# A change to a kernel

A Trainium2 kernel in raw Bass. Each change is traced through the code before it is run; then its result is given, and at the end why.

## The inputs

From the reference program:

~~~python
D_MODEL = 1024
BATCH = 1
SEQ = 1024
DEPTH = 1
A_HEADS = 4
A_QK_DIM = 64
A_WIDTH = A_HEADS * 2 * A_QK_DIM
Q_BLOCK = 128
N_BUCKETS = 32
MAX_DISTANCE = 128
B_HEADS = 4
B_HEAD_DIM = 64
B_WIDTH = B_HEADS * B_HEAD_DIM
B_DECAY_LORA = 64
B_AAA_LORA = 64
B_GATE_LORA = 128
B_LNX_EPS = 64e-5
C_GROUPS = 4
C_GROUP_DIM = 64
C_WIDTH = C_GROUPS * C_GROUP_DIM
CHUNK = 128
A_COLS = 3 * A_WIDTH
B_COLS = 3 * B_WIDTH + B_DECAY_LORA + B_AAA_LORA + B_GATE_LORA
C_COLS = 2 * C_WIDTH
IN_COLS = A_COLS + B_COLS + C_COLS
MIX_WIDTH = A_WIDTH + B_WIDTH + C_WIDTH
N_EXPERTS = 64
TOP_K = 8
N_GROUPS = 8
TOPK_GROUPS = 4
EXPERTS_PER_GROUP = N_EXPERTS // N_GROUPS
D_EXPERT = 256
D_SHARED = 256
ROUTED_SCALE = 2.5
EXPERT_BLOCK = 256
RMS_EPS = 1e-6
kernel_name = 'hybrid_diffattn_rwkv7_gmlp_moe_block'
~~~

The reference program's inputs, by name, type and shape:

~~~text
x: float32 [1, 1024, 1024]
c: float32 [1, 1024]
w_ada: float32 [1, 1024, 6144]
b_ada: float32 [1, 6144]
norm_pre_mix: float32 [1, 1024]
norm_post_mix: float32 [1, 1024]
norm_pre_ffn: float32 [1, 1024]
norm_post_ffn: float32 [1, 1024]
w_in: float32 [1, 1024, 3072]
w_out: float32 [1, 1024, 1024]
rel_bias_table: float32 [32, 4]
diff_lambda: float32 [1, 4, 64]
diff_subln: float32 [1, 128]
rwkv_mu: float32 [1, 1024]
rwkv_w0: float32 [1, 256]
rwkv_w2: float32 [1, 64, 256]
rwkv_a0: float32 [1, 256]
rwkv_a2: float32 [1, 64, 256]
rwkv_g2: float32 [1, 128, 256]
rwkv_k_k: float32 [1, 256]
rwkv_k_a: float32 [1, 256]
rwkv_r_k: float32 [1, 4, 64]
rwkv_lnx_g: float32 [1, 256]
rwkv_lnx_b: float32 [1, 256]
gmlp_ln_g: float32 [1, 256]
gmlp_ln_b: float32 [1, 256]
gmlp_w_s: float32 [1, 4, 128, 128]
gmlp_b_s: float32 [1, 4, 128]
router_w: float32 [1, 1024, 64]
router_bias: float32 [1, 64]
exp_w1: float32 [1, 64, 1024, 256]
exp_w3: float32 [1, 64, 1024, 256]
exp_w2: float32 [1, 64, 256, 1024]
shared_w1: float32 [1, 1024, 256]
shared_w3: float32 [1, 1024, 256]
shared_w2: float32 [1, 256, 1024]
~~~

## The kernel

This version passes the check below. Parts that the changes do not touch are left out, as marked.

~~~python
import concourse.bass as bass
from concourse import mybir
from contextlib import ExitStack
import math
import numpy as np
F32 = mybir.dt.float32
F32R = mybir.dt.float32r
ALU = mybir.AluOpType
ACT = mybir.ActivationFunctionType
AX = mybir.AxisListType
P = 128
D = 1024
S = 1024
NT = S // P
KC = D // P
BANK = 512
# ... lines 17 to 33 left out
        self.eng, self.sem, self.n = eng, sem, 0
# ... lines 35 to 42 left out
def project(nc, io, dr, keep):
# ... lines 44 to 50 left out
    with ExitStack() as ctx:
        sb = lambda n, s, dt=F32: ctx.enter_context(nc.sbuf_tensor(n, s, dt))
        spent = keep["spent"]
        def sem(n):
            spent.append(ctx.enter_context(nc.semaphore(n)))
            return spent[-1]
        hT = [sb(f"hT_{n}", [P, KC, S], F32R) for n in ("high", "low")]
# ... lines 58 to 72 left out
        bank = [ctx.enter_context(nc.psum_tensor(f"pbank{n}", [P, BANK], F32)) for n in range(8)]
# ... lines 74 to 81 left out
        ident, upper, eps = keep["ident"], keep["upper"], keep["eps"]
# ... lines 83 to 112 left out
        pieces = [slice(2 * i, 2 * i + 2) for i in range(4)]
        block = ctx.enter_context(nc.Block())
        @block.sync
        def _(sp):
            rows = lambda name: io[name][0].rearrange("(n p) -> n p", p=P)
            for at, name, n in ((0, "b_ada", 48), (48, "norm_pre_mix", 8), (56, "norm_post_mix", 8), (64, "norm_pre_ffn", 8),
                                (72, "norm_post_ffn", 8), (80, "c", 8)):
                sp.dma_start(stack[at:at + n, :], rows(name)).then_inc(stack_in, 16)
# ... lines 121 to 125 left out
            def load_group(g):
                for i, k in enumerate(pieces):
                    sp.dma_start(w_raw[g % 2][:, k, :], w_view[:, k, COLS[g]:COLS[g] + BANK]).then_inc(w_in[g % 2][i], 16)
# ... lines 129 to 136 left out
            def store_pb(u):
                sp.wait_ge(proj_read, u + 1)
                g, t = u // UNITS, u % UNITS
                sp.dma_start(dr["pb"][t * P + 1:(t + 1) * P + 1, (g - PB0) * BANK:(g - PB0 + 1) * BANK], pb[u % 2][:]).then_inc(pb_out[u % 2], 16)
# ... lines 141 to 170 left out
            sp.dma_start(mix_mu[:], io["rwkv_mu"][0:1, :].partition_broadcast(P)).then_inc(mu_in, 16)
# ... lines 172 to 176 left out
            sp.dma_start(dr["rows"][0, HALF:].rearrange("(n p) -> n p", p=P), modT[:]).then_inc(rows_out, 16)
# ... lines 178 to 200 left out
        def _(act):
# ... lines 202 to 205 left out
            def split(g, i):
                act.wait_ge(w_in[g % 2][i], g // 2 * 16 + 16)
                act.copy(w_high[g % 2][:, pieces[i], :], w_raw[g % 2][:, pieces[i], :]).then_inc(high_done, 1)
            for b in range(2):
# ... lines 210 to 215 left out
                for k in range(KC):
# ... lines 217 to 220 left out
                    act.activation(hT[0][:, k, b * BANK:(b + 1) * BANK], at[:], ACT.Identity, scale=col, bias=add).then_inc(hT_high, 1)
# ... lines 222 to 227 left out
            def evacuate(u):
# ... lines 229 to 231 left out
                if g == Z:
                    act.copy(z[:, n, :], src[:]).then_inc(proj_read, 1)
                elif g in (PB0, PB1):
                    if u >= PB0 * UNITS + 2:
                        act.wait_ge(pb_out[u % 2], 16 * ((u - PB0 * UNITS) // 2))
                    act.copy(pb[u % 2][:], src[:]).then_inc(proj_read, 1)
                elif g == V:
                    act.copy(keep["v"][:, n, :], src[:]).then_inc(proj_read, 1)
                else:
# ... lines 241 to 247 left out
                    else:
                        act.copy(dst, src[:]).then_inc(proj_read, 1)
# ... lines 250 to 266 left out
        def _(dve):
# ... lines 268 to 299 left out
            def low(g, i):
                dve.wait_ge(high_done, g * 4 + i + 1)
                tt(w_low[g % 2][:, pieces[i], :], w_raw[g % 2][:, pieces[i], :], w_high[g % 2][:, pieces[i], :], ALU.subtract).then_inc(low_done, 1)
            for b in range(2):
                if b:
                    normalize_x(b)
                for k in range(KC):
# ... lines 307 to 314 left out
                    tt(hT[1][:, k, s], whole, hT[0][:, k, s], ALU.subtract).then_inc(hT_low, 1)
# ... lines 316 to 373 left out
            def bias_of(h):
                dve.wait_ge(bias_mm, h + 1)
                step.then(dve.tensor_copy(st[:, 0:1], ps_s[:, 0:1]))
                ts(bias_rows[:, h, :], ps_s[:, 0:3 * P], st[:, 0:1], None, ALU.subtract).then_inc(bias_rows_ready, 1)
# ... lines 378 to 403 left out
        def _(pe):
            mm = pe.matmul
            pe.wait_ge(stack_in, 16 * 6)
            pe.transpose(ps_m[:, 0:88], stack[:], ident[0:88, 0:88]).then_inc(stack_T, 1)
# ... lines 408 to 425 left out
            PASSES = ((0, 0), (0, 1), (1, 0))
            for u in range(6 * UNITS):
# ... lines 428 to 469 left out
                if u == 5 * UNITS + 3:
                    pe.wait_ge(mod_ready, 2)
                    pe.transpose(ps_m[0:4 * KC, P:2 * P], mod[:], ident[:]).then_inc(mod_T, 1)
# ... lines 473 to 483 left out
def attend(nc, io, dr, keep):
    with ExitStack() as ctx:
        sb = lambda n, s: ctx.enter_context(nc.sbuf_tensor(n, s, F32))
        cleared, keep["spent"] = keep["spent"], []
        spent = keep["spent"]
        def sem(n):
            spent.append(ctx.enter_context(nc.semaphore(n)))
            return spent[-1]
        ident, qT, kT, v, bias = keep["ident"], keep["qT"], keep["kT"], keep["v"], keep["bias"]
# ... lines 493 to 496 left out
        aT = [sb(f"attnT{b}", [P, (NT, NT // 2)[b], P]) for b in range(2)]
# ... lines 498 to 521 left out
        def _(sp):
            sp.dma_start(lp[:], io["diff_lambda"].rearrange("l a b -> l (a b)").partition_broadcast(P)).then_inc(consts_in, 16)
            sp.dma_start(gain[:], io["diff_subln"][0:1, :].partition_broadcast(P)).then_inc(consts_in, 16)
# ... lines 525 to 534 left out
        def _(act):
# ... lines 536 to 546 left out
            def copy_half(i, x):
# ... lines 548 to 551 left out
                act.copy(aT[i % 2][:, a:z, :], ps_t[:, 0:(z - a) * P].rearrange("p (a n) -> p a n", n=P)).then_inc(t_read, 1)
# ... lines 553 to 659 left out
SUB = P // 2
# ... lines 661 to 674 left out
def rwkv_constants(nc, io, dr, keep, sp):
    pr = lambda n: io[n][0:1, :].partition_broadcast(P)
    k = keep["rwkv"]
    for dst, src in ((k["wa0"][:, 0:BW], pr("rwkv_w0")), (k["wa0"][:, BW:], pr("rwkv_a0")),
                     (k["k_k"][:], pr("rwkv_k_k")), (k["k_a"][:], pr("rwkv_k_a")),
                     (k["r_k"][:], io["rwkv_r_k"].rearrange("l a b -> l (a b)").partition_broadcast(P)),
# ... lines 681 to 685 left out
def rwkv(nc, io, dr, keep):
    HALF = math.exp(-0.5)
    with ExitStack() as ctx:
        sb = lambda n, s: ctx.enter_context(nc.sbuf_tensor(n, s, F32))
        cleared, keep["spent"] = keep["spent"], []
        spent = keep["spent"]
        def sem(n):
            spent.append(ctx.enter_context(nc.semaphore(n)))
            return spent[-1]
        bank = [ctx.enter_context(nc.psum_tensor(f"bank{n}", [P, BANK], F32)) for n in range(8)]
        ident = keep["ident"]
# ... lines 697 to 727 left out
        half = lambda h: slice(64 * (h % 2), 64 * (h % 2) + 64)
# ... lines 729 to 739 left out
        at_mm = lambda c, k, e: (c * 7 + k) * 2 + e + 1
# ... lines 741 to 797 left out
        def _(act):
# ... lines 799 to 804 left out
            def copy_pow(c, k, e):
                dst = (pow2, pow4, pow8, None, pow2, pow4)[k]
                act.wait_ge(inv_mm, at_mm(c, k, e))
                if k in (2, 5):
                    q = act.copy(dst[:, e, 0], copies(e)[:, 0:2 * SUB].rearrange("p (h n) -> p h n", h=2))
                else:
                    q = act.copy(dst[:, e], copies(e)[:, 0:4 * SUB].rearrange("p (a h n) -> p a h n", a=2, h=2))
                if k == 4:
                    q = act.copy(rhs_half(chunk[c % 2], e), rhs_sums(e))
                q.then_inc(inv_copy, 1)
            def copy_taT(c):
                act.wait_ge(ta_mm, c + 1)
                act.copy(chunk[c % 2].taT[:], pair(bank[7][:, 2 * P:4 * P])).then_inc(taT_ready, 1)
# ... lines 818 to 830 left out
            def copy_ops(c):
                w = chunk[c % 2]
                act.wait_ge(ops_mm, c + 1)
                act.copy(arT_of[c % 3][:], bank[4][:].rearrange("p (a b n) -> p a b n", a=2, b=2))
                act.copy(w.bkT[:], bank[5][:].rearrange("p (a b n) -> p a b n", a=2, b=2)).then_inc(opsT_ready, 1)
            def copy_y(c):
# ... lines 837 to 839 left out
                act.copy(chunk[c % 2].ys[:], bank[7][:, 0:BW]).then_inc(y_copy, 1)
# ... lines 841 to 848 left out
            def new_state(c, u):
# ... lines 850 to 854 left out
                for e in range(2):
                    q = act.copy(new[half(e), :, e, :], Sx[(i + 1) % 2][half(e)])
# ... lines 857 to 862 left out
            def lr_sigmoid(c):
                act.wait_ge(lr_args, c + 1)
                act.copy(chunk[c % 2].lr[:, 0:64], mixed[c][:, 3 * BW + 64:3 * BW + 128])
                sigmoid(chunk[c % 2].lr[:, 64:256], lr_sig)
            def copy_lrT(c):
                act.wait_ge(lr_mm, c + 1)
                act.copy(chunk[c % 2].lrT[:], bank[6][:, 0:2 * P]).then_inc(lrT_ready, 1)
            def copy_gate(c):
# ... lines 871 to 873 left out
                act.copy(gate[c % 6][:], bank[7][:, 0:BW]).then_inc(g_ready, 1)
            def copy_X(c):
# ... lines 876 to 878 left out
                act.copy(chunk[c % 2].rhs[:, 1, :], bank[7][:, BW:2 * BW]).then_inc(X_ready, 1)
# ... lines 880 to 937 left out
        def _(dve):
# ... lines 939 to 948 left out
            def add(c, k, e):
                w = chunk[c % 2]
                dst, src = (w.inv[:, heads(e), :], sums(e)) if k < 4 else (rhs_half(w, e), rhs_sums(e))
                dve.wait_ge(inv_mm, at_mm(c, k, e))
# ... lines 953 to 959 left out
            def lr_values(c):
                w = chunk[c % 2]
                dve.wait_ge(lr_sig, c + 1)
                stt(w.lr[:, 64:128], w.lr[:, 64:128], 2.0, one[:].to_broadcast([P, 64]), ALU.mult, ALU.subtract).then_inc(lr_ready, 1)
# ... lines 964 to 1114 left out
        def _(pe):
# ... lines 1116 to 1178 left out
            def transpose_ta(c):
# ... lines 1180 to 1185 left out
                for a in range(2):
                    q = pe.transpose(bank[7][:, (2 + a) * P:(3 + a) * P], w.rhs[:, 0, a * P:(a + 1) * P], ident[:])
# ... lines 1188 to 1198 left out
            def state(c, u):
                w, ops = chunk[c % 2], operands_of[c % 3]
                pe.wait_ge(U_ready, 2 * c + u + 1)
                for a in range(2):
                    o = [bank[6][half(e), 2 * P + a * BD:2 * P + (a + 1) * BD] for e in range(2)]
# ... lines 1204 to 1224 left out
            def transpose_ops(c):
                w, ops = chunk[c % 2], operands_of[c % 3]
                pe.wait_ge(operands, c + 1)
                for a in range(2):
                    for x in range(2):
                        o = slice((2 * a + x) * P, (2 * a + x + 1) * P)
                        src = w.rhs[:, 0, a * P:(a + 1) * P] if x == 0 else ops[:, 0, a * P:(a + 1) * P]
                        pe.transpose(bank[4][:, o], src, ident[:])
                        q = pe.transpose(bank[5][:, o], ops[:, 1 + x, a * P:(a + 1) * P], ident[:])
                q.then_inc(ops_mm, 1)
            def grams(c):
                w = chunk[c % 2]
                pe.wait_ge(opsT_ready, c + 1)
                for a in range(2):
                    for x in range(2):
                        at = (2 * a + x) * P
                        for u in range(2):
                            for e in range(2):
                                q = mm(bank[4 + e][sub(u), at:at + P], w.bkT[half(e), a, x, sub(u)], arT_of[c % 3][half(e), a, :, sub(u)], start=True, stop=True)
                q.then_inc(gram_mm, 1)
            def A(c):
                w = chunk[c % 2]
                pe.wait_ge(masked, c + 1)
                for a in range(2):
                    for u in range(2):
                        for e in range(2):
                            q = mm(bank[4 + e][sub(u), a * SUB:(a + 1) * SUB], arT_of[c % 3][half(e), a, 0, sub(u)], w.bkT[half(e), a, 0, sub(u)], start=True, stop=True)
# ... lines 1252 to 1263 left out
            def transpose_lr(c):
# ... lines 1265 to 1270 left out
                for n in range(2):
                    q = pe.transpose(bank[6][:, n * P:(n + 1) * P], w.lr[:, n * P:(n + 1) * P], ident[:])
# ... lines 1273 to 1329 left out
E, F, TOP_K, NG, TOPK_GROUPS = 64, 256, 8, 8, 4
EG = E // NG
FC = F // P
ROUTED_SCALE = 2.5
BLOCKS = E + (S * TOP_K - E) // P
NB = BLOCKS + 6
# ... lines 1336 to 1342 stand in the diff
    def __init__(self, sb, bank, j):
        f = lambda n, *s: sb(f"{n}{j}", [P, *s])
        self.t0, self.t1, self.p0, self.p1 = bank[4 * j:4 * j + 4]
        self.ym, self.x, self.x2, self.h2, self.ysh = (f(n, D) for n in ("ymix_tile", "x_in", "x2_tile", "h2_tile", "y_shared"))
        self.yT, self.h2T = f("ymixT", KC, P), f("h2T", KC, P)
        self.sq = f("squares", D)
# ... lines 1349 to 1354 left out
        self.dest = sb(f"list_dest{j}", [P, TOP_K], mybir.dt.int32)
        self.sg, self.acts, self.aT = f("sh_sig", F), f("sh_act", F), f("sh_actT", FC, P)
def norm_route(nc, io, dr, keep):
    with ExitStack() as ctx:
        sb = lambda n, s, dt=F32: ctx.enter_context(nc.sbuf_tensor(n, s, dt))
        sem = lambda n: ctx.enter_context(nc.semaphore(n))
# ... lines 1361 to 1366 stand in the diff
        e_bias = sb("router_bias", [P, E])
        ones, strict, before = sb("ones", [P, P]), sb("strict", [P, P]), sb("group_before", [P, NG, NG])
        ids, list_at = sb("ids", [P, NT]), sb("list_at", [P, E])
        lane = [RouteLane(sb, bank, 0)]
        assert nc.sbuf_base + 3 * D * 4 == YMIX_AT
        lane.append(RouteLane(sb, bank, 1))
# ... lines 1373 to 1377 left out
        ps_a, ps_b, ps_c = lane[0].t0, lane[0].t1, lane[1].t0
# ... lines 1379 to 1392 left out
        row_of = lambda n: dr["rows"][:, n * D:(n + 1) * D].partition_broadcast(P)
        kp = lambda x: x.rearrange("(k p) n -> p k n", p=P)
        rows = lambda t: slice(t * P, (t + 1) * P)
# ... lines 1396 to 1398 left out
        def _(sp):
            load_y = lambda t: sp.dma_start(lane[t % 2].ym[:], dr["ymix"][rows(t), :]).then_inc(ym_in[t % 2], 16)
            load_x = lambda t: sp.dma_start(lane[t % 2].x[:], io["x"][0][rows(t), :]).then_inc(x_in[t % 2], 16)
            for t in range(2):
                load_x(t)
            for dst, src in ((post[:], row_of(2)), (scale[:], row_of(4)), (shift[:], row_of(3)),
                             (e_bias[:], io["router_bias"][0:1, :].partition_broadcast(P)),
                             (ones[:], io["c_ones"]), (strict[:], io["c_strict"]), (before[:], io["c_before"]),
                             (ids[:], io["c_ids"]), (list_at[:], io["c_list_at"].partition_broadcast(P)),
                             (thr[:], io["c_thresholds"]), (iota_b[:], io["c_iota_b"].partition_broadcast(P)),
# ... lines 1409 to 1424 left out
            for r in range(-1, NT + 2):
# ... lines 1426 to 1428 left out
                if r + 1 < NT:
                    t = r + 1
                    sp.wait_ge(x2_done, t + 1)
                    sp.dma_start(dr["x2"][rows(t), :], lane[t % 2].x2[:]).then_inc(x2_out[t % 2], 16)
# ... lines 1433 to 1435 left out
                    sp.dma_start(dr["h2"][rows(t), 0:D], lane[t % 2].h2[:]).then_inc(h2_out[t % 2], 16)
                if r >= 2:
                    t = r - 2
                    sp.wait_ge(ysh_done, 2 * t + 2)
                    sp.dma_start(dr["acc"][rows(t), :], lane[t % 2].ysh[:]).then_inc(acc_out[t % 2], 16)
# ... lines 1441 to 1444 left out
        def _(pool):
# ... lines 1446 to 1450 left out
            for t in range(NT):
                w = lane[t % 2]
                pool.wait_ge(pos_done, t + 1)
                pool.dma_start(dr["h2"][rows(t), D:], w.wt[:]).then_inc(W_out[t % 2], 16)
                for n in range(TOP_K):
                    pool.indirect_dma_start(flat, bass.IndirectOffsetOnAxis(ap=w.dest[:, n:n + 1], axis=0), ids[:, t:t + 1], None).then_inc(lists_out[t % 2], 16)
# ... lines 1457 to 1459 left out
            pool.indirect_dma_start(list_rows[:], None, dr["lists"], bass.IndirectOffsetOnAxis(ap=row[:], axis=0)).then_inc(rows_in, 16)
# ... lines 1461 to 1464 left out
            for n in range(3):
                pool.wait_ge(idx_ready, n + 1)
                pool.indirect_dma_start(keep["xg"][n][:], None, dr["h2"], bass.IndirectOffsetOnAxis(ap=idx[n][:], axis=0),
                                         bounds_check=S - 1, oob_is_err=False).then_inc(keep["xg_in"][n], 16)
        @block.scalar
        def _(act):
# ... lines 1471 to 1473 left out
            def y_copy(t):
# ... lines 1475 to 1478 left out
                act.copy(w.yT[:, 0:4, :], k4(w.t0[:]))
                act.copy(w.yT[:, 4:8, :], k4(w.t1[:])).then_inc(yT_done, 1)
            def y_norm(t):
                w = lane[t % 2]
                act.wait_ge(proj_mm, t + 1)
                act.activation(w.sq[:, 0:BANK], w.p0[:], ACT.Square, accum_out=w.st[:, 0:1])
                act.activation(w.sq[:, BANK:], w.p1[:], ACT.Square, accum_out=w.st[:, 1:2]).then_inc(sq_done, 1)
# ... lines 1486 to 1494 left out
            def h_copy(t):
# ... lines 1496 to 1499 left out
                act.copy(w.h2T[:, 0:4, :], k4(w.t0[:]))
                act.copy(w.h2T[:, 4:8, :], k4(w.t1[:])).then_inc(h2T_done, 1)
            def shared_sig(t):
                w = lane[t % 2]
                act.wait_ge(arg_done, t + 1)
                step.then(act.activation(w.sg[:], w.sg[:], ACT.Exp, scale=-1.0))
                step.then(act.activation(w.sg[:], w.sg[:], ACT.Ln, bias=ones[:, 0:1]))
                act.activation(w.sg[:], w.sg[:], ACT.Exp, scale=-1.0).then_inc(sig_done, 1)
# ... lines 1508 to 1511 left out
            def shared_out(t):
# ... lines 1513 to 1517 left out
                for n, src in enumerate((w.p0, w.p1)):
                    act.wait_ge(down_mm, 2 * t + n + 1)
                    act.copy(w.ysh[:, n * BANK:(n + 1) * BANK], src[:]).then_inc(ysh_done, 1)
# ... lines 1521 to 1538 left out
        def _(dve):
# ... lines 1540 to 1543 left out
            def x_rows(t):
# ... lines 1545 to 1552 left out
                stt(w.x2[:, 0:BANK], w.p0[:], w.st[:, 4:5], post[:, 0:BANK], ALU.mult, ALU.mult)
                stt(w.x2[:, BANK:], w.p1[:], w.st[:, 4:5], post[:, BANK:], ALU.mult, ALU.mult).then_inc(xn_done, 1)
# ... lines 1555 to 1567 left out
            def shared_arg(t):
                w = lane[t % 2]
                dve.wait_ge(up_mm, t + 1)
                ts(w.sg[:], w.p1[:, 0:F], -80.0, None, ALU.max).then_inc(arg_done, 1)
            def shared_act(t):
# ... lines 1573 to 1576 left out
                step.then(tt(w.sg[:], w.sg[:], w.p1[:, 0:F], ALU.mult))
                tt(w.acts[:], w.sg[:], w.p1[:, F:2 * F], ALU.mult).then_inc(act_done, 1)
            def copy_act(t):
# ... lines 1580 to 1583 left out
                dve.tensor_copy(w.aT[:], w.p0[:, F:2 * F].rearrange("p (k n) -> p k n", k=FC)).then_inc(aT_done, 1)
# ... lines 1585 to 1631 left out
            def block_counts():
                dve.wait_ge(sched_mm, 1)
                step.then(dve.tensor_copy(cnt[:], ps_a[0:E, 0:1]))
# ... lines 1635 to 1641 left out
            def block_rows():
                dve.wait_ge(sched_mm, 3)
                step.then(stt(row_f[:], ps_b[:, 2 * E:2 * E + 1], float(LISTS), iota_c[:], ALU.mult, ALU.add))
                step.then(tt(row_f[:], row_f[:], ps_b[:, 2 * E + 1:2 * E + 2], ALU.subtract))
                ts(row[:], row_f[:], float(E * LISTS), None, ALU.min).then_inc(row_ready, 1)
                e_raw, slot = (ps_a[:, n * NB:(n + 1) * NB] for n in range(2))
                ts(tab[0:1, 0, :], e_raw[0:1, :], E - 1.0, None, ALU.min)
                dve.tensor_copy(tab[0:1, 1, :], slot[0:1, :])
                dve.tensor_copy(tab[0:1, 2, 0:E], ps_b[0:1, E:2 * E])
                ts(tab[0:1, 3, 0:E], ps_b[0:1, E:2 * E], 4.0, None, ALU.mult)
# ... lines 1652 to 1685 left out
        def _(pe):
            mm = pe.matmul
            def transpose_y(t):
# ... lines 1689 to 1695 left out
                for k in range(KC):
                    q = pe.transpose((w.t0, w.t1)[k // 4][:, (k % 4) * P:(k % 4 + 1) * P], w.ym[:, k * P:(k + 1) * P], ident[:])
                q.then_inc(yT_mm, 1)
            def project(t):
# ... lines 1700 to 1703 left out
                for n in range(2):
                    if t >= 4:
                        pe.wait_ge(ysh_done, 2 * (t - 4) + n + 1)
                    for k in range(KC):
                        q = mm((w.p0, w.p1)[n][:], w.yT[:, k, :], w_out[:, k, n * BANK:(n + 1) * BANK], start=(k == 0), stop=(k == KC - 1))
                q.then_inc(proj_mm, 1)
            def up(t, half):
                w = lane[t % 2]
                if half == 0:
# ... lines 1713 to 1716 left out
                for k in range(half * KC // 2, (half + 1) * KC // 2):
                    q = mm(w.p1[:].rearrange("p (a n) -> p a n", a=2), w.h2T[:, k, :], ws13[:, :, k, :], start=(k == 0), stop=(k == KC - 1))
                if half:
                    q.then_inc(up_mm, 1)
            def transpose_h(t):
# ... lines 1722 to 1728 left out
                for k in range(KC):
                    q = pe.transpose((w.t0, w.t1)[k // 4][:, (k % 4) * P:(k % 4 + 1) * P], w.h2[:, k * P:(k + 1) * P], ident[:])
# ... lines 1731 to 1745 left out
            def transpose_act(t):
                w = lane[t % 2]
                pe.wait_ge(act_done, t + 1)
                for k in range(FC):
                    q = pe.transpose(w.p0[:, F + k * P:F + (k + 1) * P], w.acts[:, k * P:(k + 1) * P], ident[:])
                q.then_inc(aT_mm, 1)
            def down(t):
                w = lane[t % 2]
                pe.wait_ge(aT_done, t + 1)
                for n in range(2):
                    for k in range(FC):
                        q = mm((w.p0, w.p1)[n][:], w.aT[:, k, :], ws2[:, k, n * BANK:(n + 1) * BANK], start=(k == 0), stop=(k == FC - 1))
# ... lines 1758 to 1761 left out
            for r in range(NT + 2):
# ... lines 1763 to 1773 left out
                if r == NT:
                    pe.wait_ge(pos_done, NT)
                    mm(ps_a[0:E, 0:1], seen[:], ones[:, 0:1], start=True, stop=True).then_inc(sched_mm, 1)
                if r == NT + 1:
                    pe.wait_ge(sched_ends, 1)
                    mm(ps_b[:, E:2 * E], nbc[:], upper[0:E, 0:E], start=True, stop=True)
                    mm(ps_a[:, 0:NB], ones[0:E, :], ind[:], start=True, stop=True)
                    mm(ps_b[:, 2 * E:2 * E + 1], ind[:, 0:P], ones[0:E, 0:1], start=True, stop=True)
                    mm(ps_b[:, 2 * E + 1:2 * E + 2], ind[:, 0:P], nblk[:], start=True, stop=True)
                    mm(ps_a[:, NB:2 * NB], slot_step[:], ind[:], start=True, stop=True).then_inc(sched_mm, 1)
# ... lines 1784 to 1791 left out
                if r == NT + 1:
                    pe.wait_ge(rows_in, 16)
                    pe.transpose(ps_c[:, 0:P], list_rows[:], ident[:]).then_inc(rows_T, 1)
# ... lines 1795 to 1801 left out
def experts(nc, io, dr, keep):
    I32 = mybir.dt.int32
    DE = D + E
    with ExitStack() as ctx:
        sb = lambda n, s, dt=F32: ctx.enter_context(nc.sbuf_tensor(n, s, dt))
        sem = lambda n: ctx.enter_context(nc.semaphore(n))
        pt = lambda n: ctx.enter_context(nc.psum_tensor(n, [P, BANK], F32))
        ident, tab, lists = keep["ident"], keep["tab"], keep["list_ids"]
        raw = keep["w_experts"]
        w13 = raw[:, :, 0:2 * KC * F].rearrange("p s (a k f) -> p s a k f", a=2, k=KC)
        w2 = raw[:, :, 2 * KC * F:].rearrange("p s (k d) -> p s k d", k=FC)
        w13_s = [[sb(f"w13_{n}{j}", [P, 2, KC, F], F32R) for n in ("high", "low")] for j in range(2)]
# ... lines 1814 to 1824 stand in the diff
        ps_h, ps_a = pt("ps_h"), pt("ps_a")
        held = sem("held")
# ... lines 1827 to 1832 stand in the diff
                             "at_mm", "aT_ready", "dn_mm", "y_ready", "e_y_out", "e_y_free"))
        TURNS = (BLOCKS + 3) // 4
        block = ctx.enter_context(nc.Block())
        def n_blocks(eng):
            return eng.value_load(tab[0:1, 2, E - 1:E], min_val=E, max_val=BLOCKS)
        def entry(eng, which, n, hi):
            return eng.value_load(tab[0:1, which, bass.ds(n, 1)], min_val=0, max_val=hi)
        @block.sync
        def _(sp):
            def load(e, s, turn, after):
                if after is not None:
                    sp.wait_ge(w_low, sp.value_load(tab[0:1, 3, bass.ds(after, 1)], min_val=4, max_val=4 * BLOCKS))
                if after is not None or s >= PREFETCHED:
                    load_up(sp, io, keep, e, s)
                if after is not None or s:
                    before = (s - 1) % SLOTS
                    sp.wait_ge(w2_in[before], turn * 32 + (32 if s else 0))
                    sp.sem_inc(w2_ready, 1)
                if after is not None:
                    sp.wait_ge(dn_mm, sp.value_load(tab[0:1, 2, bass.ds(after, 1)], min_val=1, max_val=BLOCKS) + 1)
                if after is not None or s >= PREFETCHED:
                    load_down(sp, io, keep, e, s)
                sp.wait_ge(w13_in[s], turn * 128 + 128)
                sp.sem_inc(w13_ready, 1)
            for s in range(SLOTS):
                load(s, s, 0, None)
            with sp.Fori(1, E // SLOTS) as i:
                for s in range(SLOTS):
# ... lines 1861 to 1871 stand in the diff
            pool.sem_inc(y_free, 1)
            def gather(n, j):
                pool.wait_ge(idx_ready, n + 1)
                pool.sem_inc(held, 1)
                pool.indirect_dma_start(xg[j][:], None, dr["h2"], bass.IndirectOffsetOnAxis(ap=idx[j][:], axis=0),
                                         bounds_check=S - 1, oob_is_err=False).then_inc(xg_in[j], 16)
            for j in range(2):
                pool.wait_ge(acc_out[j], 8 * NT)
            with pool.Fori(0, TURNS) as i:
                with pool.If(nb > i * 4):
                    for j in range(4):
# ... lines 1883 to 1891 left out
                        pool.indirect_dma_start(dr["acc"], bass.IndirectOffsetOnAxis(ap=sidx[j % 2][:], axis=0), y[j % 2][:], None,
                                                bounds_check=S - 1, oob_is_err=False, compute_op=ALU.add).then_inc(y_out, 16)
            pool.wait_ge(y_out, (nb + 3) // 4 * 64)
        @block.scalar
        def _(act):
            nb = n_blocks(act)
            act.sem_inc(y_ready, 1)
            def x_copy(n):
# ... lines 1900 to 1944 stand in the diff
                dve.tensor_tensor(xT[1][:, 4:8, :], ps_x[1][:].rearrange("p (k n) -> p k n", k=4), xT[0][:, 4:8, :], ALU.subtract).then_inc(x_low, 1)
                dve.tensor_copy(wslot[j][:], xg[j][:, bass.ds(entry(dve, 0, n, E - 1) + D, 1)]).then_inc(xw_ready, 1)
# ... lines 1947 to 1956 stand in the diff
                with dve.If(nb > i * 4):
                    for j in range(4):
# ... lines 1959 to 1970 stand in the diff
        @block.tensor
        def _(pe):
            nb = n_blocks(pe)
            pe.sem_inc(dn_mm, 1)
            def x_transpose(n, j, turn):
                pe.wait_ge(xg_in[j], turn * 16 + 16)
                for k in range(KC):
                    q = pe.transpose(ps_x[k // 4][:, (k % 4) * P:(k % 4 + 1) * P], xg[j][:, 0:D].rearrange("p (c k) -> p k c", k=KC)[:, k, :], ident[:])
                q.then_inc(x_mm, 1)
            def up(n, par):
                pe.wait_ge(w_low, n * 4 + 4)
                pe.wait_ge(x_low, n + 1)
                for k in range(KC):
                    for m, (a, z) in enumerate(PASSES):
                        q = pe.matmul(ps_h[:].rearrange("p (a n) -> p a n", a=2), xT[a][:, k, :], w13_s[par][z][:, :, k, :],
                                      start=(k == 0 and m == 0), stop=(k == KC - 1 and m == 2))
                q.then_inc(up_mm, 1)
            x_transpose(0, 0, 0)
            up(0, 0)
            x_transpose(1, 1, 0)
            with pe.Fori(0, TURNS) as i:
                with pe.If(nb > i * 4):
                    for j in range(4):
# ... lines 1994 to 2000 stand in the diff
                        e, w = entry(pe, 0, b, E - 1), entry(pe, 1, b, SLOTS - 1)
                        pe.wait_ge(w2_ready, e + 1)
# ... lines 2003 to 2011 stand in the diff
    for which, name in enumerate(("exp_w1", "exp_w3")):
        view = io[name][0].rearrange("e (p k) f -> e p k f", p=P)[bass.ds(e, 1)].squeeze(0)
        for quarter in range(4):
            k = slice(quarter * KC // 4, (quarter + 1) * KC // 4)
            eng.dma_start(w13[:, which, k], view[:, k, :]).then_inc(keep["w13_in"][s], 16)
def load_down(eng, io, keep, e, s):
    w2 = keep["w_experts"][:, s, 2 * KC * F:].rearrange("p (k d) -> p k d", k=FC)
    view = io["exp_w2"][0].rearrange("e (p k) d -> e p k d", p=P)[bass.ds(e, 1)].squeeze(0)
    for half in range(FC):
        eng.dma_start(w2[:, half], view[:, half, :]).then_inc(keep["w2_in"][s], 16)
def finish(nc, io, dr, keep, out):
    with ExitStack() as ctx:
        sb = lambda n, s: ctx.enter_context(nc.sbuf_tensor(n, s, F32))
        sem = lambda n: ctx.enter_context(nc.semaphore(n))
        post = keep["post2"]
# ... lines 2027 to 2051 left out
        def _(dve):
            step = Steps(dve, dve_step)
            dve.wait_ge(keep["post_in"], 16)
# ... lines 2055 to 2064 left out
def constants():
# ... lines 2066 to 2071 left out
    half = s // SUB == t // SUB
    sub = lambda x: x[:, 0:SUB] | x[:, SUB:P]
    block = s // 16 == t // 16
    masks = [lower & block, half & lower & ~block, upper & block, s == t]
    return {
# ... lines 2077 to 2079 left out
        "c_mask4": f(np.stack([sub(half & x) for x in (upper, s <= t, upper, s <= t)], 1)),
        "c_masks": f(np.stack([sub(x) for x in masks], 1)),
        "c_cum": f(-math.exp(-0.5) * (half & (s <= t))),
# ... lines 2083 to 2087 left out
        "c_slot_step": f(np.broadcast_to([[(e + 1) % SLOTS - e % SLOTS] for e in range(E)], (E, P))),
# ... lines 2089 to 2096 left out
def build(nc, io, out, dr):
    with ExitStack() as ctx:
        sb = lambda n, s: ctx.enter_context(nc.sbuf_tensor(n, s, F32))
        keep = {"spent": [], "ident": sb("ident", [P, P]), "upper": sb("upper", [P, P]), "eps": sb("eps", [P, 4])}
        consts_in = ctx.enter_context(nc.semaphore("masks_in"))
        eps_done = ctx.enter_context(nc.semaphore("eps_done"))
        with nc.Block() as block:
            @block.sync
            def _(sp):
                sp.dma_start(keep["ident"][:], io["c_ident"]).then_inc(consts_in, 16)
# ... lines 2107 to 2114 left out
        with ExitStack() as qkv:
            for n, s in (("qT", [P, AH, S]), ("kT", [P, AH, S]), ("v", [P, NT, AW])):
                keep[n] = qkv.enter_context(nc.sbuf_tensor(n, s, F32))
            keep["bias"] = nc.alloc_sbuf_tensor_at("bias", [P, AH, 2 * P], F32, offset=BIAS_AT)
            project(nc, io, dr, keep)
            keep["rwkv_in"] = ctx.enter_context(nc.semaphore("rwkv_in"))
            at, keep["rwkv"] = RWKV_AT, {}
            for n, s in (("wa0", [P, 2 * BW]), ("k_k", [P, BW]), ("k_a", [P, BW]), ("r_k", [P, BW]), ("lnx_g", [P, BW]),
                         ("lnx_b", [P, BW]), ("wa2", [P, 2 * BW]), ("g2", [P, BW]), ("mask4", [P, 4, SUB]), ("masks", [P, 4, SUB]), ("cum_m", [P, P]),
                         ("halves_m", [P, 2])):
                keep["rwkv"][n] = nc.alloc_sbuf_tensor_at(n, s, F32, offset=at)
                at += 4 * math.prod(s[1:])
            keep["mixed"] = [nc.alloc_sbuf_tensor_at(f"p_mixed{j}", [P, B_COLS], F32, offset=MIXED_AT + j * B_COLS * 4) for j in range(NT)]
# ... lines 2128 to 2130 left out
        keep["tab"] = ctx.enter_context(nc.sbuf_tensor("tab", [1, 4, NB], mybir.dt.int32))
        keep["ym_in"] = [ctx.enter_context(nc.semaphore(f"ymix_in{j}")) for j in range(2)]
        keep["ymix_first"] = [nc.alloc_sbuf_tensor_at(f"ymix_first{j}", [P, D], F32, offset=YMIX_AT + j * D * 4) for j in range(2)]
        keep["idx_ready"] = ctx.enter_context(nc.semaphore("idx_ready"))
        keep["idx"] = [ctx.enter_context(nc.sbuf_tensor(f"idx{j}", [P, 1], mybir.dt.int32)) for j in range(4)]
        keep["xg_in"], keep["acc_out"] = ([ctx.enter_context(nc.semaphore(f"{n}{j}")) for j in range(m)] for n, m in (("xg_in", 4), ("acc_out", 2)))
        keep["xg"] = [nc.alloc_sbuf_tensor_at(f"gathered{j}", [P, D + E], F32, offset=XG_AT + j * (D + E) * 4) for j in range(4)]
        for n in ("w13_in", "w2_in"):
# ... lines 2139 to 2151 stand in the diff
DUMP = ["rows", "pb", "ymix", "x2", "h2", "acc", "out_x"]
_INS = ['x', 'c', 'w_ada', 'b_ada', 'norm_pre_mix', 'norm_post_mix', 'norm_pre_ffn', 'norm_post_ffn',
        'w_in', 'w_out', 'rel_bias_table', 'diff_lambda', 'diff_subln', 'rwkv_mu', 'rwkv_w0', 'rwkv_w2', 'rwkv_a0', 'rwkv_a2',
        'rwkv_g2', 'rwkv_k_k', 'rwkv_k_a', 'rwkv_r_k', 'rwkv_lnx_g', 'rwkv_lnx_b', 'gmlp_ln_g', 'gmlp_ln_b', 'gmlp_w_s', 'gmlp_b_s',
        'router_w', 'router_bias', 'exp_w1', 'exp_w3', 'exp_w2', 'shared_w1', 'shared_w3', 'shared_w2']
def kernel(**inputs):
# ... lines 2158 to 2161 left out
    for name, a in [(n, np.ascontiguousarray(inputs[n])) for n in _INS] + list(constants().items()):
        arrays[f"in_{name}"] = a
        io[name] = nc.dram_tensor(f"in_{name}", a.shape, mybir.dt.from_np(a.dtype), kind="ExternalInput").ap()
    out = nc.dram_tensor("out_x", (1, S, D), F32, kind="ExternalOutput").ap()
    dr = {
        "rows": nc.dram_tensor("rows", (1, 6 * D), F32).ap(),
        "pb": nc.dram_tensor("pb", (S + 1, B_COLS), F32).ap(),
        "mixed": nc.dram_tensor("mixed", (S, B_COLS), F32).ap(),
        "bias_by_dist": nc.dram_tensor("bias_by_dist", (AH, P, 3 * P), F32).ap(),
        "x2": nc.dram_tensor("x2", (S, D), F32).ap(),
        "h2": nc.dram_tensor("h2", (S + P, D + E), F32).ap(),
        "lists": nc.dram_tensor("lists", (E * LISTS + 1, P), F32).ap(),
        "acc": nc.dram_tensor("acc", (S + P, D), F32).ap(),
        "ymix": nc.dram_tensor("ymix", (S, D), F32).ap(),
# ... lines 2176 to 2179 left out
~~~

## The check

Each version is built for the chip and then run in the instruction-level simulator with its race detector on. The run must end, and the outputs must be finite and agree with the reference within bounds. A version can fail by a data race, a semaphore race, a deadlock, NaN or inf, wrong values, a read of memory that it has not written, or a refusal by the build. The simulator fills memory that was never written with NaN and refuses most reads of bytes that still belong to an earlier tile.

## Change 1, to the kernel above

~~~diff
--- before.py
+++ after.py
@@ -1336,7 +1336,7 @@
 SLOTS, PREFETCHED = 4, 2
 MIXED_AT = 111 * 1024
 YMIX_AT = 165504
-W_OUT_AT, RWKV_AT, BIAS_AT, XG_AT = 191 * 1024, 171 * 1024, 202 * 1024, 196 * 1024
+W_OUT_AT, RWKV_AT, BIAS_AT, XG_AT = 191 * 1024, 171 * 1024, 202 * 1024, 197 * 1024 - 64
 LISTS = S // P
 DROP = -3.0e38
 class RouteLane:
@@ -1361,6 +1361,7 @@
         cleared = keep["spent"]
         bank = [ctx.enter_context(nc.psum_tensor(f"rbank{n}", [P, BANK], F32)) for n in range(8)]
         ident, upper, w_out, seen, tab, lists = (keep[n] for n in ("ident", "upper", "w_out", "seen", "tab", "list_ids"))
+        sb("spare", [P, D])
         w_r = sb("router_w", [P, KC, E])
         ws13, ws2 = sb("shared_w13", [P, 2, KC, F]), sb("shared_w2", [P, FC, D])
         post, scale, shift = sb("post_scale", [P, D]), sb("scale2", [P, D]), sb("shift2", [P, D])
@@ -1814,11 +1815,16 @@
         wslot = [sb(f"slot_w{j}", [P, 1]) for j in range(4)]
         sidx = [sb(f"scatter_idx{j}", [P, 1], I32) for j in range(2)]
         y = [sb(f"y_rows{j}", [P, D]) for j in range(2)]
-        sg, acts, aT = sb("silu_g", [P, F]), sb("act", [P, F]), sb("actT", [P, FC, P])
+        sg, aT = sb("act", [P, F]), sb("actT", [P, P])
+        aT_s = [sb(f"actT_{n}", [P, P], F32R) for n in ("high", "low")]
+        w2_low = sb("w2_low", [P, 2, BANK], F32R)
+        w2_high = [sb("w2_high0", [P, BANK], F32R)]
         assert nc.sbuf_base <= XG_AT
         sb("gathered", [P, (XG_AT - nc.sbuf_base) // 4 + 4 * DE])
         idx, xg, acc_out = keep["idx"], keep["xg"], keep["acc_out"]
         xT = [sb(f"xT_{n}", [P, KC, P], F32R) for n in ("high", "low")]
+        w2_high.append(sb("w2_high1", [P, BANK], F32R))
+        w2_s = [[w2_high[n][:], w2_low[:, n]] for n in range(2)]
         PASSES = ((0, 0), (0, 1), (1, 0))
         PIECES = [(which, slice(half * KC // 2, (half + 1) * KC // 2)) for which in range(2) for half in range(2)]
         ps_x, ps_y = [pt(f"ps_x{n}") for n in range(2)], [pt(f"ps_y{n}") for n in range(2)]
@@ -1827,6 +1833,7 @@
         w13_in, w2_in = keep["w13_in"], keep["w2_in"]
         w13_ready, w2_ready, dve_step = sem("w13_ready"), sem("w2_ready"), sem("e_dve_step")
         w_high, w_low, x_low = sem("w_high"), sem("w_low"), sem("x_low")
+        aT_high, d_high, d_low = sem("aT_high"), sem("w2_high"), sem("w2_low")
         xg_in, idx_ready = keep["xg_in"], keep["idx_ready"]
         x_mm, x_copied, xw_ready, up_mm, silu_done, act_ready, at_mm, aT_ready, dn_mm, y_ready, y_out, y_free = (
             sem(n) for n in ("x_mm", "x_copied", "xw_ready", "up_mm", "silu_done", "act_ready",
@@ -1861,11 +1868,12 @@
                     load(i * SLOTS + s, s, i, i * SLOTS + s - SLOTS)
             sp.wait_ge(w2_in[SLOTS - 1], E // SLOTS * 32)
             sp.sem_inc(w2_ready, 1)
-            sp.dma_start(keep["post2"][:], dr["rows"][:, 5 * D:6 * D].partition_broadcast(P)).then_inc(keep["post_in"], 16)
             for half in range(2):
                 sp.wait_ge(w_low, sp.value_load(tab[0:1, 3, E - SLOTS + 1 + half:E - SLOTS + 2 + half], min_val=4, max_val=4 * BLOCKS))
                 for t in range(4 * half, 4 * half + 4):
                     sp.dma_start(keep["x2"][half][:, t % 4, :], dr["x2"][t * P:(t + 1) * P, :]).then_inc(keep["x2_in"][half], 16)
+            sp.wait_ge(dn_mm, sp.value_load(tab[0:1, 2, E - SLOTS + 1:E - SLOTS + 2], min_val=1, max_val=BLOCKS) + 1)
+            sp.dma_start(keep["post2"][:], dr["rows"][:, 5 * D:6 * D].partition_broadcast(P)).then_inc(keep["post_in"], 16)
         @block.gpsimd
         def _(pool):
             nb = n_blocks(pool)
@@ -1900,45 +1908,65 @@
                 act.wait_ge(x_mm, n + 1)
                 act.copy(xT[0][:, 0:4, :], ps_x[0][:].rearrange("p (k n) -> p k n", k=4))
                 act.copy(xT[0][:, 4:8, :], ps_x[1][:].rearrange("p (k n) -> p k n", k=4)).then_inc(x_copied, 1)
-            def split(n, par):
+            def split(n, par, pieces):
                 e, w = entry(act, 0, n, E - 1), entry(act, 1, n, SLOTS - 1)
                 act.wait_ge(w13_ready, e + 1)
-                for which, k in PIECES:
+                for which, k in pieces:
                     act.copy(w13_s[par][0][:, which, k], w13[:, bass.ds(w, 1), which, k].squeeze(1)).then_inc(w_high, 1)
+            def down_operands(n):
+                act.wait_ge(at_mm, n + 1)
+                act.copy(aT_s[0][:], ps_a[:, P:2 * P]).then_inc(aT_high, 1)
+                e, w = entry(act, 0, n, E - 1), entry(act, 1, n, SLOTS - 1)
+                act.wait_ge(w2_ready, e + 1)
+                for half in range(2):
+                    act.copy(w2_s[half][0], w2[:, bass.ds(w, 1), 1, half * BANK:(half + 1) * BANK].squeeze(1)).then_inc(d_high, 1)
             def silu(n):
                 act.wait_ge(up_mm, n + 1)
                 act.activation(sg[:], ps_h[:, 0:F], ACT.Silu).then_inc(silu_done, 1)
             act.wait_ge(acc_out[0], 8 * NT)
-            split(0, 0)
+            split(0, 0, PIECES)
             x_copy(0)
             act.wait_ge(acc_out[1], 8 * NT)
-            split(1, 1)
+            split(1, 1, PIECES)
             silu(0)
             x_copy(1)
+            split(2, 0, PIECES[:2])
+            down_operands(0)
             with act.Fori(0, TURNS) as i:
                 with act.If(nb > i * 4):
                     for j in range(4):
                         b = i * 4 + j
-                        split(b + 2, j % 2)
+                        split(b + 2, j % 2, PIECES[2:])
                         act.wait_ge(act_ready, b + 1)
                         silu(b + 1)
                         x_copy(b + 2)
+                        split(b + 3, (j + 1) % 2, PIECES[:2])
                         act.wait_ge(y_free, b + 1)
                         act.wait_ge(dn_mm, b + 2)
                         act.copy(y[j % 2][:, 0:BANK], ps_y[0][:])
                         act.copy(y[j % 2][:, BANK:], ps_y[1][:]).then_inc(y_ready, 1)
+                        down_operands(b + 1)
         @block.vector
         def _(dve):
             step = Steps(dve, dve_step)
             nb = n_blocks(dve)
             def index(n, j):
                 dve.tensor_copy(idx[j][:], lists[:, bass.ds(n, 1)]).then_inc(idx_ready, 1)
-            def split_rest(n, par):
+            def split_rest(n, par, pieces):
                 w = entry(dve, 1, n, SLOTS - 1)
-                for m, (which, k) in enumerate(PIECES):
+                for m in pieces:
+                    which, k = PIECES[m]
                     dve.wait_ge(w_high, n * 4 + m + 1)
                     dve.tensor_tensor(w13_s[par][1][:, which, k], w13[:, bass.ds(w, 1), which, k].squeeze(1),
                                       w13_s[par][0][:, which, k], ALU.subtract).then_inc(w_low, 1)
+            def down_rest(n):
+                w = entry(dve, 1, n, SLOTS - 1)
+                dve.wait_ge(aT_high, n + 1)
+                dve.tensor_tensor(aT_s[1][:], ps_a[:, P:2 * P], aT_s[0][:], ALU.subtract).then_inc(aT_ready, 1)
+                for half in range(2):
+                    dve.wait_ge(d_high, n * 2 + half + 1)
+                    dve.tensor_tensor(w2_s[half][1], w2[:, bass.ds(w, 1), 1, half * BANK:(half + 1) * BANK].squeeze(1), w2_s[half][0],
+                                      ALU.subtract).then_inc(d_low, 1)
             def x_rest(n, j):
                 dve.wait_ge(x_copied, n + 1)
                 dve.tensor_tensor(xT[1][:, 0:4, :], ps_x[0][:].rearrange("p (k n) -> p k n", k=4), xT[0][:, 0:4, :], ALU.subtract)
@@ -1947,10 +1975,10 @@
             def activate(n, j):
                 dve.wait_ge(silu_done, n + 1)
                 dve.wait_ge(xw_ready, n + 1)
-                dve.scalar_tensor_tensor(acts[:], sg[:], wslot[j][:], ps_h[:, F:2 * F], ALU.mult, ALU.mult).then_inc(act_ready, 1)
-            split_rest(0, 0)
+                dve.scalar_tensor_tensor(sg[:], sg[:], wslot[j][:], ps_h[:, F:2 * F], ALU.mult, ALU.mult).then_inc(act_ready, 1)
+            split_rest(0, 0, (0, 1, 2, 3))
             x_rest(0, 0)
-            split_rest(1, 1)
+            split_rest(1, 1, (0, 1, 2, 3))
             activate(0, 0)
             x_rest(1, 1)
             with dve.Fori(0, TURNS) as i:
@@ -1959,12 +1987,14 @@
                         b = i * 4 + j
                         dve.wait_ge(at_mm, b + 1)
                         dve.wait_ge(dn_mm, b + 1)
-                        dve.tensor_copy(aT[:], ps_a[:, 0:F].rearrange("p (k n) -> p k n", k=FC)).then_inc(aT_ready, 1)
+                        dve.tensor_copy(aT[:], ps_a[:, 0:P])
                         dve.wait_ge(y_free, b + 1)
                         dve.wait_ge(idx_ready, b + 1)
                         step.then(dve.tensor_copy(sidx[j % 2][:], idx[j][:]))
                         index(b + 4, j)
-                        split_rest(b + 2, j % 2)
+                        split_rest(b + 2, j % 2, (0, 1))
+                        down_rest(b)
+                        split_rest(b + 2, j % 2, (2, 3))
                         activate(b + 1, (j + 1) % 4)
                         x_rest(b + 2, (j + 2) % 4)
                     step.restart()
@@ -1994,7 +2024,7 @@
                         b = i * 4 + j
                         pe.wait_ge(act_ready, b + 1)
                         for k in range(FC):
-                            q = pe.transpose(ps_a[:, k * P:(k + 1) * P], acts[:].rearrange("p (c k) -> p k c", k=FC)[:, k, :], ident[:])
+                            q = pe.transpose(ps_a[:, k * P:(k + 1) * P], sg[:].rearrange("p (c k) -> p k c", k=FC)[:, k, :], ident[:])
                         q.then_inc(at_mm, 1)
                         up(b + 1, (j + 1) % 2)
                         x_transpose(b + 2, (j + 2) % 4, i + (j + 2) // 4)
@@ -2003,9 +2033,11 @@
                         pe.wait_ge(aT_ready, b + 1)
                         pe.wait_ge(y_ready, b + 1)
                         for n in range(2):
-                            for k in range(FC):
-                                q = pe.matmul(ps_y[n][:], aT[:, k, :], w2[:, bass.ds(w, 1), k, n * BANK:(n + 1) * BANK].squeeze(1),
-                                              start=(k == 0), stop=(k == FC - 1))
+                            pe.matmul(ps_y[n][:], aT[:], w2[:, bass.ds(w, 1), 0, n * BANK:(n + 1) * BANK].squeeze(1), start=True, stop=False)
+                        for n in range(2):
+                            pe.wait_ge(d_low, b * 2 + n + 1)
+                            for m, (a, z) in enumerate(PASSES):
+                                q = pe.matmul(ps_y[n][:], aT_s[a][:], w2_s[n][z], start=False, stop=(m == 2))
                         q.then_inc(dn_mm, 1)
 def load_up(eng, io, keep, e, s):
     w13 = keep["w_experts"][:, s, 0:2 * KC * F].rearrange("p (a k f) -> p a k f", a=2, k=KC)
@@ -2139,13 +2171,13 @@
             keep[n] = [ctx.enter_context(nc.semaphore(f"{n}{s}")) for s in range(SLOTS)]
         keep["w_out"] = nc.alloc_sbuf_tensor_at("w_out", [P, KC, D], F32, offset=W_OUT_AT)
         rwkv(nc, io, dr, keep)
-        keep["post2"] = sb("post2", [P, D])
         keep["post_in"], keep["x2_in"] = ctx.enter_context(nc.semaphore("post_in")), [ctx.enter_context(nc.semaphore(f"x2_kept_in{n}")) for n in range(2)]
         slots_at = (nc.sbuf_base + 31) // 32 * 32
         keep["w_experts"] = nc.alloc_sbuf_tensor_at("w_experts", [P, SLOTS, 3 * KC * F], F32, offset=slots_at)
         with nc.sbuf_tensor("w_prefetched", [P, PREFETCHED, 3 * KC * F], F32):
             norm_route(nc, io, dr, keep)
         with nc.sbuf_tensor("w_slots", [P, SLOTS, 3 * KC * F], F32):
+            keep["post2"] = nc.alloc_sbuf_tensor_at("post2", [P, D], F32, offset=slots_at + (3 * KC + 2 * KC) * F * 4)
             keep["x2"] = [nc.alloc_sbuf_tensor_at(f"x2_kept{half}", [P, 4, D], F32, offset=slots_at + (1 + half) * 3 * KC * F * 4) for half in range(2)]
             experts(nc, io, dr, keep)
             finish(nc, io, dr, keep, out)
~~~

### Trace

1. Hunks, in order.
   - `XG_AT` goes from 200704 to 201664.
   - `norm_route` gains `spare` [P, D].
   - `experts` drops `acts`, shrinks `aT`, and adds `aT_s`, `w2_low`, `w2_high` and `w2_s`.
   - New semaphores are `aT_high`, `d_high` and `d_low`.
   - SP moves the `post2` load last, behind `dn_mm`.
   - ACT `split` takes pieces; `down_operands` is new, in the prologue and at the end of each trip.
   - DVE `split_rest` takes pieces; `down_rest` is new; `activate` writes `sg` in place.
   - PE transposes `sg`; the down product uses one F32 half plus three F32R passes for the other half.
   - `post2` moves into slot 1 of `w_experts`.

2. Does SBUF hold the top? `gathered` covers 4 × 1088 × 4 = 17408 bytes from 201664, ending at 219072. `xT` adds 2 × 4096, giving 227264. `w2_high1` adds 2048, giving 229312. The 224 KiB limit of a partition is 229376, so at most 64 bytes remain. Below `XG_AT`, old `sg`, `acts`, `aT` took 3072 bytes. The new set takes 1024 + 512 + 1024 + 4096 + 2048 = 8704, which is 5632 more. The base falls by 4096 (`post2`) and the bound rises by 960, so 576 bytes of the old slack are consumed. That slack depends on lines 2128 to 2130, which are left out; the total cannot be formed.

3. Does `assert nc.sbuf_base + 3 * D * 4 == YMIX_AT` still hold? `post2` removes 4096 bytes before `w_prefetched`, and `spare` returns 4096 after it. Addresses from `w_r` on are unchanged. The three gathers in `norm_route` end at 201664 + 3 × 4352 = 214720, inside the old `w_out` range 195584 to 228352 as before. This closes.

4. Is `post2` safe at its new address? The offset is 40 × 256 × 4 = 40960, which is slot 1 (24576) plus 16384: the first half of that slot's w2 area. Its last expert is 61 = E - SLOTS + 1. The load waits `dn_mm` for `tab[2, 61] + 1`, and `dn_mm` starts with one extra increment, so every block through expert 61 has finished its down product. The SP already waited `w2_in[1]` when loading s = 2. `x2_kept0` covers 24576 to 40960, so there is no overlap. This closes.

5. `sg` is now both activation result and transpose source. Can `silu(b + 1)` overwrite it too early? It waits `up_mm` b + 2, raised by `up(b + 1)`, which PE issues after the transposes of b. The Trainium skill's tensor-engine page says matmuls start and complete in program order, and a transpose is such a matmul. This closes.

6. Are the splits one block ahead safe? In trip b, `split(b + 3, (j + 1) % 2, PIECES[:2])` overwrites high operands read by `up(b + 1)`; ACT has passed `up_mm` b + 2 in `silu(b + 1)`. DVE `split_rest(b + 2, j % 2, (0, 1))` overwrites low operands of `up(b)`; DVE has passed `at_mm` b + 1, which PE raises after `up(b)`. `w_high` is raised in piece order across the divided calls, so `n * 4 + m + 1` still matches. Table reads go to index 130 of 133 entries. This closes.

7. Down operands. `aT` and `aT_s[1]` are written by DVE after `dn_mm` b + 1; `aT_s[0]` and `w2_high` by ACT after `dn_mm` b + 2, for block b + 1. PE waits `aT_ready` b + 1, and `d_low` 2b + 1 and 2b + 2, before reading. The `aT` copy has no increment, but precedes the `aT_ready` instruction on DVE's FIFO. Accumulation opens with `start=True` once in each of two different banks. This closes.

8. `ps_a` is read by two engines. ACT's `act.wait_ge(at_mm, n + 1)` then `ps_a[:, P:2 * P]`; DVE's `dve.wait_ge(at_mm, b + 1)` then `ps_a[:, 0:P]`. Are they ordered? For block 0, both need `at_mm` >= 1 and DVE's other wait, `dn_mm` >= 1, is met by `pe.sem_inc(dn_mm, 1)`. The `aT_high` wait comes only later, in `down_rest`. So the reads are unordered in one bank and the same quadrants. The PSUM page of the Trainium skill says such a pair can collide, reads against reads included, and return wrong data. Both are reads, so no stored byte is contested; it is a possible fault, dependent on overlap in time.

9. Is every ACT wait satisfiable? Count `at_mm`. Its printed increment is PE's `q.then_inc(at_mm, 1)` after the transposes, once per trip; PE's prologue (`x_transpose(0, 0, 0)`, `up(0, 0)`, `x_transpose(1, 1, 0)`) has none, and after the loop body's `q.then_inc(dn_mm, 1)` comes `def load_up`.
   - Prologue: `down_operands(0)` needs `at_mm` >= 1, raised by PE in trip 0, after `act_ready` 1 from `activate(0, 0)`. It is met.
   - Trip b = 0: `down_operands(1)` needs 2, raised by PE in trip 1.
   - Middle trip b = 5: `down_operands(6)` needs 7, raised by PE in trip 6.
   - Last trip, with T executed turns, T = ceil(nb / 4): b = 4T - 1, and `down_operands(4T)` needs `at_mm` >= 4T + 1.

10. Can anything supply that last increment? PE runs the same `with pe.If(nb > i * 4)` over the same turns, so trips are b = 0 to 4T - 1 and `at_mm` ends at 4T. With nb = 100, T = 25: `at_mm` stops at 100 and ACT asks for 101. The prior version's ACT never waited on `at_mm`; DVE asks at most b + 1 = 4T. The other lookahead waits have matching prologue work: `up_mm` has `up(0, 0)`, `x_mm` has two extra transposes, `dn_mm` has the `sem_inc`. `at_mm` has no such extra. Pool lines 1883 to 1891 are left out, but the diff does not alter them. A constant extra `at_mm` there would let DVE read `ps_a` before its transpose in the passing kernel, so they cannot be the source. ACT never leaves its last trip and the block never closes.

11. Earlier circular waits? Trip b of DVE needs `aT_high` b + 1, from ACT's previous `down_operands(b)`, itself after PE's trip-b transposes. PE's down product needs `aT_ready` and `d_low` from DVE in trip b. ACT's `dn_mm` b + 2 follows. No cycle appears before the end, with each expert holding at least one block.

12. Weighing. The certain fault is the unmatched `at_mm` wait at the last `down_operands(b + 1)`, met on every schedule and for every nb. The unordered `ps_a` reads come earlier but matter only if the detector counts a read against a read. The space total is unproven but looks deliberately fitted. The forecast is a hang: ACT waits for a transpose of block 4T that PE never issues.

Verdict before the run: it deadlocks (chance of passing: 3 in 100).

### Result

The version failed with a data race.

~~~text
PsumBankConflict: PSUM bank conflict (core 0): DVE READ(ps_a) and the earlier Activation READ(ps_a) both use PSUM bank 5, partitions 0-31, and nothing orders them: the earlier instruction is Activation instruction #854 and engine DVE is only synchronized with Activation instructions through #851.
Prior Instruction I-10565 : ACT TensorCopy wait:S[at_mm]>=1 out=[dt.float32r@actT_high_set:[[128, 128], [1, 128]]] in=[dt.float32@ps_a_set+128:[[512, 128], [1, 128]]]  update:S[aT_high]++1
Current Instruction I-11319 : DVE TensorCopy wait:S[dn_mm]>=R[DVE_tmp_11315] out=[dt.float32@actT_set:[[128, 128], [1, 128]]] in=[dt.float32@ps_a_set:[[512, 128], [1, 128]]] 
~~~

## Trying a fix

Step 8 found this: Activation #854 is `down_operands(0)` reading `ps_a` from column 128; DVE, synchronized only through #851, copies columns 0 to 127 in bank 5. `aT_high` must precede that copy, so it moves into `down_rest`. Steps 9 and 10 give the last trip's unmatched `at_mm` wait, mended too.

~~~diff
--- before.py
+++ after.py
@@ -1932,9 +1932,9 @@
             x_copy(1)
             split(2, 0, PIECES[:2])
-            down_operands(0)
             with act.Fori(0, TURNS) as i:
                 with act.If(nb > i * 4):
                     for j in range(4):
                         b = i * 4 + j
+                        down_operands(b)
                         split(b + 2, j % 2, PIECES[2:])
                         act.wait_ge(act_ready, b + 1)
@@ -1946,5 +1946,4 @@
                         act.copy(y[j % 2][:, 0:BANK], ps_y[0][:])
                         act.copy(y[j % 2][:, BANK:], ps_y[1][:]).then_inc(y_ready, 1)
-                        down_operands(b + 1)
         @block.vector
         def _(dve):
@@ -1963,4 +1962,5 @@
                 w = entry(dve, 1, n, SLOTS - 1)
                 dve.wait_ge(aT_high, n + 1)
+                dve.tensor_copy(aT[:], ps_a[:, 0:P])
                 dve.tensor_tensor(aT_s[1][:], ps_a[:, P:2 * P], aT_s[0][:], ALU.subtract).then_inc(aT_ready, 1)
                 for half in range(2):
@@ -1988,5 +1988,4 @@
                         dve.wait_ge(at_mm, b + 1)
                         dve.wait_ge(dn_mm, b + 1)
-                        dve.tensor_copy(aT[:], ps_a[:, 0:P])
                         dve.wait_ge(y_free, b + 1)
                         dve.wait_ge(idx_ready, b + 1)
~~~

Both DVE reads of `ps_a` now follow `aT_high`, and `aT_ready` still comes after them, before PE writes the bank again. Calling `down_operands(b)` at the head of each trip keeps ACT's order and drops only the call for block 4T, so `at_mm` is asked for 4T at most. No space or semaphore is added. What remains is a fault hidden behind the first, in the reused `post2` space or the left-out lines; the printed waits cover it. Chance of passing: 88 in 100.

The patched version passed the check.

The run confirms that the patched version passes; the `at_mm` hang was never run alone, so no run shows it, and the version was not run on a chip. The patch cures the conflict and gives up the overlap of the two reads. "`aT_high` must precede that copy" is too strong: a second bank would also do. "the printed waits cover it" is false for left-out lines.

## Why change 1 failed

The deciding rule is the simulator's: ScalarE and VectorE must not use one bank and quadrant with nothing ordering them, reads against reads and disjoint columns included; the Trainium skill's PSUM page has the chip's side, that the two must not use it at the same time. Before the change only DVE read `ps_a`.

The hang's rule is that a wait may ask for no more increments than are raised.

A chip would be harmed whenever the reads overlap: the page measures error 1004 and mostly wrong data. This kernel was not run on a chip.

The trace in hindsight. Step 8 found the exact pair, cited the page, then played it down: "Both are reads, so no stored byte is contested". Step 12 ranked it below the hang, saying it matters "only if the detector counts a read against a read". The result counts a PSUM bank conflict as a data race, and the page that step 8 cites names reads against reads. The printed waits leave the two reads unordered, and the pair occurs in trip 0, before the last trip's end.

Steps 9 and 10 hold by the count. That hang was not run, since the conflict stopped the simulator first. The patched version does not have it: `down_operands(b)` now opens each trip, so the largest wait is 4T.

To carry over. When a change moves part of a PSUM read to a second engine, check that a wait orders the two engines' reads wherever they share a bank and a quadrant, even at disjoint columns; one producer semaphore that releases both gives no such order. Rank such a conflict by the trip in which it occurs, ahead of a hang at the loop's end.
